# A change to a kernel

A Trainium2 kernel in Tile for eight cores. Each change is traced through the code before it is run; then its result is given, and at the end why.

## The inputs

From the reference program:

~~~python
D_MODEL = 1024
BATCH = 1
SEQ = 512
DEPTH = 2
HEAD_DIM = 64
NA_HEADS = 8
DIFF_HEADS = 4
GQA_Q_HEADS = 8
GQA_KV_HEADS = 2
BRANCH_WIDTH = 512
N_BRANCHES = 3
D_FF = 2816
GRID_W = 64
NA_WIN_ROWS = 8
NA_WIN_COLS = 16
WINDOW = 128
BLOCK = 128
T5_BUCKETS = 32
T5_MAX_DIST = 128
T5_HEADS = DIFF_HEADS + GQA_Q_HEADS
NEG_INF = -1e30
EPS = 1e-6
PROJ_SPLITS = (
    NA_HEADS * HEAD_DIM, NA_HEADS * HEAD_DIM, NA_HEADS * HEAD_DIM,
    DIFF_HEADS * 2 * HEAD_DIM, DIFF_HEADS * 2 * HEAD_DIM, DIFF_HEADS * 2 * HEAD_DIM,
    GQA_Q_HEADS * HEAD_DIM, GQA_KV_HEADS * HEAD_DIM, GQA_KV_HEADS * HEAD_DIM,
)
W_IN_COLS = sum(PROJ_SPLITS)
PROJ_OFFSETS = tuple(sum(PROJ_SPLITS[:i + 1]) for i in range(len(PROJ_SPLITS) - 1))
kernel_name = "hybrid_parallel_gated_encoder"
_drawn_inputs = setup_float32
def setup_float32(seed: int = 0) -> dict:
    key = jax.random.key(0)
    ks = jax.random.split(key, 16)
    def nrm(k, shape, scale):
        return jax.random.normal(k, shape, jnp.float32) * scale
    return {
        "x": nrm(ks[0], (BATCH, SEQ, D_MODEL), 1.0),
        "w_in": nrm(ks[1], (DEPTH, D_MODEL, W_IN_COLS), D_MODEL ** -0.5),
        "w_branch": nrm(ks[2], (DEPTH, N_BRANCHES, BRANCH_WIDTH, D_MODEL), BRANCH_WIDTH ** -0.5),
        "w_gate": nrm(ks[3], (DEPTH, D_MODEL, N_BRANCHES * D_MODEL), D_MODEL ** -0.5),
        "b_gate": nrm(ks[4], (DEPTH, N_BRANCHES * D_MODEL), 0.02),
        "w_o": nrm(ks[5], (DEPTH, D_MODEL, D_MODEL), D_MODEL ** -0.5),
        "norm_g": 1.0 + nrm(ks[6], (DEPTH, 3, D_MODEL), 0.02),
        "final_g": 1.0 + nrm(ks[7], (D_MODEL,), 0.02),
        "ffn_w_gate": nrm(ks[8], (DEPTH, 2, D_MODEL, D_FF), D_MODEL ** -0.5),
        "ffn_w_up": nrm(ks[9], (DEPTH, 2, D_MODEL, D_FF), D_MODEL ** -0.5),
        "ffn_w_down": nrm(ks[10], (DEPTH, 2, D_FF, D_MODEL), D_FF ** -0.5),
        "na_rpb": nrm(ks[11], (DEPTH, NA_HEADS, 2 * NA_WIN_ROWS - 1, 2 * NA_WIN_COLS - 1), 0.1),
        "diff_lambda": nrm(ks[12], (DEPTH, 4, HEAD_DIM), 0.1),
        "diff_subln_g": 1.0 + nrm(ks[13], (DEPTH, 2 * HEAD_DIM), 0.02),
        "gqa_sink": nrm(ks[14], (DEPTH, GQA_Q_HEADS), 0.5),
        "rel_bias_table": nrm(ks[15], (T5_BUCKETS, T5_HEADS), 0.1),
    }
def setup_float32(seed=0):
    import zlib
    import numpy as np
    out = dict(_drawn_inputs(seed))
    spreads = {}
    factors = {'b_gate': 8.0,
     'final_g': 2.855,
     'na_rpb': 6.242,
     'diff_lambda': 2.699,
     'diff_subln_g': 4.578,
     'gqa_sink': 8.0}
    for name, (base, spread) in spreads.items():
        noise = np.random.default_rng([zlib.crc32(name.encode()), seed]).standard_normal(out[name].shape)
        drawn = base * np.exp(spread * noise) if base else spread * noise
        out[name] = __import__('jax').numpy.asarray(drawn.astype(out[name].dtype))
    for name, factor in factors.items():
        out[name] = (out[name] * factor).astype(out[name].dtype)
    return out
def setup_inputs():
    return {k: jnp.asarray(v).astype(jnp.bfloat16) for k, v in setup_float32(0).items()}
~~~

## The kernel

This version passes the check below. Parts that the changes do not touch are left out, as marked.

~~~python
import math
import ml_dtypes
import numpy as np
from concourse import bass, mybir
BF = mybir.dt.bfloat16
F32 = mybir.dt.float32
ALU = mybir.AluOpType
ACT = mybir.ActivationFunctionType
GROUPS = [list(range(8))]
EPS = 1e-6
HT = 256
NEG = -1e30
# ... lines 13 to 32 left out
def _consts():
# ... lines 34 to 43 left out
    par = np.zeros((8, 2), np.float32)
    par[0::2, 0] = 1.0
    par[1::2, 1] = 1.0
    return np.eye(128).astype(bf), onehot, namask, par
def kernel(tc, ins, outs):
    nc = tc.nc
    v, sc, gp, te, sy = nc.vector, nc.scalar, nc.gpsimd, nc.tensor, nc.sync
# ... lines 51 to 65 left out
    ):
        def psum(dtype=F32, n=512):
            return pp.tile([128, n], dtype, tag="ps", name="ps")
        def bc_cols(ap, n):
            return ap.unsqueeze(1).broadcast_to([ap.shape[0], n, ap.shape[1]])
        xa = [sp.tile([128, 2, 1024], BF, tag=f"got{s}", bufs=1, name="xa") for s in range(2)]
# ... lines 72 to 76 left out
        ident = kp.tile([128, 128], BF, name="ident")
        sc.dma_start(out=ident[:], in_=d_ident[:, :])
        grow = kp.tile([8, 128], BF, name="grow")
        sc.dma_start(out=grow[:], in_=ins["norm_g"][0, 0].rearrange("(k p) -> k p", p=128))
        onehot = kp.tile([33, 1024], BF, name="onehot")
        sc.dma_start(out=onehot[:], in_=d_onehot[:, :])
        namask = kp.tile([128, 64], BF, name="namask")
        sc.dma_start(out=namask[:], in_=d_namask[:, :])
# ... lines 85 to 96 left out
        def load_ffn(l, i):
# ... lines 98 to 101 left out
            for c0, ws in ((0, gs), (352, us)):
                for q in range(0, 8, 2):
                    wdma(w[:, q : q + 2, c0 : c0 + 352], ws[:, q : q + 2, :])
# ... lines 105 to 121 left out
        par = kp.tile([128, 2], F32, name="par")
        sy.dma_start(out=par[:], in_=d_par[bass.ds(pid, 1), :].broadcast_to([128, 2]))
# ... lines 124 to 144 left out
        win, wgt, wac, wbb, wo = {}, {}, {}, {}, {}
        def load_attn(l, part):
            if part == 0:
                win[l] = wp.tile([128, 8, 768], BF, tag="win", name=f"win{l}")
            w, src = win[l], ins["w_in"][l]
            def col(c0, off, n):
                for k in range(0, 8, 512 // n):
                    wdma(
                        w[:, k : k + 512 // n, c0 : c0 + n],
# ... lines 154 to 195 left out
        ps = psum()
        for _ in range(8):
            te.matmul(ps[:], lhsT=ones[:], rhs=wake[:], start=True, stop=True)
        inv = kp.tile([8, 1], BF, name="inv")
        v.memset(inv[:], 1.0 / 1024)
        mhalf = kp.tile([128, 2], F32, name="mhalf")
        v.memset(mhalf[:], -0.5)
        scrap = kp.tile([128, 1], F32, name="scrap")
        def warm_table(func):
            sc.activation(scrap[:], mhalf[:, 0:1], func)
        warm_table(ACT.Silu)
        identf = kp.tile([128, 128], F32, name="identf")
        xres = [kp.tile([128, HT], F32, name=f"xres{s}") for s in range(2)]
        g32 = kp.tile([128, 7], F32, name="g32")
# ... lines 210 to 216 stand in the diff
            te.transpose(ps[:, 0:7], graw[:], ident[0:7, 0:7])
            v.tensor_copy(g32[:], ps[:, 0:7])
            v.tensor_scalar(hg32[:], g32[:], 0.5, None, ALU.mult)
            pt = psum(BF, 1024)
            for b in range(4):
                te.transpose(pt[:, b * 128 : (b + 1) * 128], xin[:, b, :], ident[:])
            for s in range(2):
                sc.copy(xres[s][:], pt[:, s * HT : (s + 1) * HT])
                next_xg(s, 1)
        def next_xg(s, gi):
            t = sp.tile([128, HT], F32, tag=f"xgo{s}", bufs=1, name="xgo")
            v.tensor_scalar(t[:], xres[s][:], g32[:, gi : gi + 1], None, ALU.mult)
            xgo[s] = t
        gk = kp.tile([128, 8], F32, name="gk")
        def first_g():
            ps = psum(BF, 1024)
            te.transpose(ps[:, 0:8], grow[:], ident[0:8, 0:8])
            v.tensor_copy(gk[:], ps[:, 0:8])
        def first(s):
            o = Half()
            def turn_x():
                o.bank = [psum(BF, 1024) for _ in range(2)]
                for k in range(8):
                    for b in range(2):
                        c0 = (k % 4) * HT + b * 128
                        te.transpose(
                            o.bank[k // 4][:, c0 : c0 + 128], xa[s][:, b, k * 128 : (k + 1) * 128], ident[:]
                        )
            def scale_x():
                o.xg = sp.tile([128, 8, HT], BF, tag=f"xg{s}", bufs=1, name="xg")
                for k in range(8):
                    src = o.bank[k // 4][:, (k % 4) * HT : (k % 4 + 1) * HT]
                    if k in (0, 1, 2, 4, 6):
                        v.tensor_scalar(o.xg[:, k, :], src, gk[:, k : k + 1], None, ALU.mult)
                    else:
                        sc.activation(o.xg[:, k, :], src, ACT.Copy, scale=gk[:, k : k + 1])
            def norm_x():
                ss = sp.tile([128, 2], F32, tag=f"rct{s}", bufs=1, name="ss")
                for b in range(2):
                    junk = sp.tile([128, 1024], BF, tag=f"yac{s}", bufs=1, name="junk")
                    sc.activation(junk[:], xa[s][:, b, :], ACT.Square, scale=1.0 / 32, accum_out=ss[:, b : b + 1])
                t = sp.tile([128, 2], F32, tag=f"rcu{s}", bufs=1, name="rcu")
# ... lines 259 to 265 stand in the diff
            with tc.collective(
                replica_groups=GROUPS, shared_outs=[d for d, *_ in items], sems=len(items), stream=stream
            ) as cc:
                incs = []
                for sem, (d, s_, mode, pat) in zip(cc.sems, items):
                    incs.append(cc.remote_dma_broadcast_einops(d, s_, remote_sem=sem, **{mode: pat}))
                for sem, inc, (d, *_) in zip(cc.sems, incs, items):
                    cc.wait_inc(sem, inc, acquire=[d])
        def send_x(s, gi, o, src):
            msg = sp.tile([128, HT], BF, tag=f"msg{s}", bufs=1, name="msg")
            v.scalar_tensor_tensor(msg[:], src, hg32[:, gi : gi + 1], xgo[s][:], ALU.mult, ALU.add)
            o.xg = sp.tile([128, 8, HT], BF, tag=f"xg{s}", bufs=1, name="xg")
            bcasts(f"x{s}", [(o.xg[:], msg[:], "repeat", "R p f -> S p R f")])
        def add_term(s, gi, o, src):
            v.scalar_tensor_tensor(xres[s][:], src, 0.5, xres[s][:], ALU.mult, ALU.add)
            o.sq = sp.tile([128, HT], BF, tag=f"sq{s}", bufs=1, name="sq")
            sc.activation(o.sq[:], xres[s][:], ACT.Square)
            o.later = lambda: next_xg(s, gi + 1)
        def send_q(s, o):
            ps = psum()
            te.matmul(ps[:, 0:HT], lhsT=ones[:], rhs=o.sq[:], start=True, stop=True)
            row = sp.tile([1, HT], BF, tag=f"row{s}", bufs=1, name="row")
            sc.copy(row[:], ps[0:1, 0:HT])
            o.sg = sp.tile([8, HT], BF, tag=f"sg{s}", bufs=1, name="sg")
            bcasts(f"q{s}", [(o.sg[:], row[:], "repeat", "R p f -> S (R p) f")])
        def rcol(s, o):
# ... lines 292 to 294 left out
            ps = psum()
            for b in range(2):
                te.matmul(
# ... lines 298 to 300 left out
            v.tensor_scalar(t[:], ps[:, 0:2], EPS, None, ALU.add)
# ... lines 302 to 304 left out
        def rdiag(s, rc):
            dg = sp.tile([128, HT], BF, tag=f"rdg{s}", bufs=1, name="rdg")
            for b in range(2):
                v.tensor_scalar(dg[:, b * 128 : (b + 1) * 128], ident[:], rc[:, b : b + 1], None, ALU.mult)
            return dg
        def rbc(s, dg):
            ps = psum()
            te.matmul(ps[:, 0:HT], lhsT=ones[:], rhs=dg[:], start=True, stop=True)
            r = sp.tile([128, HT], F32, tag=f"r{s}", name="r")
            sc.copy(r[:], ps[:, 0:HT])
            return r
        MS = (128, 128, 96)
        def reduce_mm(got):
            ps = psum()
            for r_ in range(8):
                te.matmul(ps[:, 0:HT], lhsT=ident[:], rhs=got[:, r_, :], start=r_ == 0, stop=r_ == 7)
            return ps
        def ffn_half(s, l, i, inp, pend, first_=False, last=False, during_down=None):
            w, d = wgu[l, i], wd[l, i]
            banks, gus, sis, acts = {}, {}, {}, {}
            def up(j, e):
                if e == 0:
                    banks[j] = psum()
                for k in range(8):
                    te.matmul(
# ... lines 330 to 335 left out
            def up_rest():
                banks[2] = psum()
                for k in range(8):
                    for b in range(2):
                        te.matmul(
# ... lines 341 to 347 left out
            def act_rest(rc):
                si = sp.tile([128, 2, 96], BF, tag=f"sr{s}", bufs=1, name="sr")
                t = sp.tile([128, 2, 96], BF, tag=f"tr{s}", bufs=1, name="tr")
                for b in range(2):
                    c0 = b * 192
                    sc.activation(si[:, b, :], banks[2][:, c0 : c0 + 96], ACT.Silu, scale=rc[:, b : b + 1])
                    v.scalar_tensor_tensor(
                        t[:, b, :], banks[2][:, c0 + 96 : c0 + 192], rc[:, b : b + 1], si[:, b, :], ALU.mult, ALU.mult
                    )
                return t
            def turn_rest(t):
                pt = psum(BF, 1024)
                for b in range(2):
                    te.transpose(pt[0:96, b * 128 : (b + 1) * 128], t[:, b, :], ident[:])
                a = sp.tile([128, HT], BF, tag=f"act{s}2", bufs=1, name="act")
                sc.copy(a[0:96], pt[0:96, 0:HT])
                acts[2] = a
            def gu(j):
                t = sp.tile([128, 2, HT], BF, tag=f"gu{s}", bufs=2, name="gu")
                v.tensor_tensor(t[:], banks[j][:].rearrange("p (e t) -> p e t", e=2), bc_cols(r[:], 2), ALU.mult)
                si = sp.tile([128, HT], BF, tag=f"si{s}", bufs=2, name="si")
                sc.activation(si[:], t[:, 0, :], ACT.Silu)
                gus[j], sis[j] = t, si
            def fin(j):
                a = sp.tile([128, HT], BF, tag=f"act{s}{j}", bufs=1, name="act")
                v.tensor_tensor(a[:], sis[j][:], gus[j][:, 1, :], ALU.mult)
                acts[j] = a
            if first_:
                up(0, 0)
                up(0, 1)
                up_rest()
                rc = rcol(s, inp)
            else:
# ... lines 381 to 413 stand in the diff
                        c0 = (2 * q + e) * 128
                        for j in js:
                            te.matmul(
                                db[q][:, e * HT : (e + 1) * HT],
                                lhsT=d[0 : MS[j], j, c0 : c0 + 128],
                                rhs=acts[j][0 : MS[j], :],
                                start=j == 2 and e == 0,
# ... lines 421 to 433 stand in the diff
                if q == 3:
                    v.tensor_copy(dst[:, 0:HT], db[q][:, 0:HT])
                    sc.copy(dst[:, HT:512], db[q][:, HT:512])
                elif q == 1:
                    v.tensor_copy(dst, db[q][:])
                else:
# ... lines 440 to 445 stand in the diff
            for b in range(2):
                db = [psum(), psum()]
                for j in (2, 0, 1):
                    for m in range(8):
                        te.matmul(
                            db[m // 4][:, (m % 4) * 128 : (m % 4 + 1) * 128],
                            lhsT=d[0 : MS[j], j, m * 128 : m * 128 + 128],
                            rhs=acts[j][0 : MS[j], b * 128 : (b + 1) * 128],
# ... lines 454 to 458 left out
                sc.copy(part[:, 0:4, :].rearrange("p e t -> p (e t)"), db[0][:])
                v.tensor_copy(part[:, 4:8, :].rearrange("p e t -> p (e t)"), db[1][:])
                got = sp.tile([128, 8, 128], BF, tag=f"md{b}", bufs=1, name="gotb")
                bcasts(f"a{b}", [(got[:], part[:], "rearrange", "R p S f -> S p R f")])
                gots.append(got)
            return gots
        def own_turned():
            t = sp.tile([128, 4, 128], F32, tag="sx", bufs=4, name="xt")
            ps = psum()
            for b in range(4):
                te.transpose(
# ... lines 470 to 473 left out
        def final_tail(xt, blocks, got, ch):
            o, n = Half(), len(blocks)
            def red():
                o.ps = psum()
                for b in range(n):
                    for r_ in range(8):
                        te.matmul(
                            o.ps[:, b * 128 : (b + 1) * 128],
                            lhsT=got[:, r_, b * 128 : (b + 1) * 128],
                            rhs=ident[:],
                            start=r_ == 0,
                            stop=r_ == 7,
                        )
            def upd():
                y = sp.tile([128, n, 128], F32, tag="gr", bufs=3, name="y")
                for b, t in enumerate(blocks):
                    v.scalar_tensor_tensor(
                        y[:, b, :], o.ps[:, b * 128 : (b + 1) * 128], 0.5, xt[:, t, :], ALU.mult, ALU.add
                    )
                o.msg_ = sp.tile([128, n * 65], F32, tag=f"ymsg{ch}", bufs=1, name="ymsg")
                v.tensor_tensor(
                    o.msg_[:, 0 : n * 64].bitcast(BF).rearrange("p (b f) -> p b f", b=n), y[:], bc_cols(gfr[:], n), ALU.mult
                )
                ss = o.msg_[:, n * 64 :]
                for b in range(n):
                    junk = sp.tile([128, 128], BF, tag="dsq", name="junk")
                    sc.activation(junk[:], y[:, b, :], ACT.Square, scale=1.0 / 32, accum_out=ss[:, b : b + 1])
                o.out = sp.tile([128, 8, n * 65], F32, tag=f"xg{ch}", bufs=1, name="out")
                bcasts(f"x{ch}", [(o.out[:], o.msg_[:], "repeat", "R p f -> S p R f")])
            def store():
                t = sp.tile([128, n], F32, tag=f"rcu{ch}", bufs=1, name="rf")
                ss = o.out[:, :, n * 64 :]
                v.tensor_reduce(t[:], ss.rearrange("p r b -> p b r"), mybir.AxisListType.X, ALU.add)
                t2 = sp.tile([128, n], F32, tag=f"rcv{ch}", bufs=1, name="rf2")
                gp.tensor_scalar(t2[:], t[:], EPS, None, ALU.add)
                rc = sp.tile([128, n], F32, tag=f"rc{ch}", name="rf3")
                gp.tensor_tensor(rc[:], t2[:], mhalf[:, 0:n], ALU.pow)
                for b, tb in enumerate(blocks):
                    res = sp.tile([128, 8, 128], BF, tag=f"yac{tb % 2}", bufs=1, name="res")
                    src = o.out[:, :, b * 64 : (b + 1) * 64].bitcast(BF)
                    v.tensor_scalar(res[:, 0:6, :], src[:, 0:6, :], rc[:, b : b + 1], None, ALU.mult)
                    sc.activation(res[:, 6:8, :], src[:, 6:8, :], ACT.Copy, scale=rc[:, b : b + 1])
# ... lines 516 to 522 stand in the diff
            o = Half()
# ... lines 524 to 538 stand in the diff
                add_term(s, gi, o, o.ps[:, 0:HT])
            def ssq():
                send_q(s, o)
            o.pre, o.red, o.msg, o.upd, o.ssq = pre, red, msg, upd, ssq
            return o
        nab, bdt, bgt, neglam, subs, hb, nsink, ebs, nraw = {}, None, None, {}, {}, {}, {}, {}, {}
        t5w = None
        def t5_vectors():
            for which, scr in ((0, scr_d), (1, scr_g)):
                vec = sp.tile([128, 1024], BF, tag=f"md{which}", bufs=1, name="vec")
                tb = tabs[:, which : which + 1].broadcast_to([33, 128])
                for hf in range(2):
                    ps = psum()
                    te.matmul(ps[:], lhsT=tb, rhs=onehot[:, hf * 512 : (hf + 1) * 512], start=True, stop=True)
                    sc.activation(vec[:, hf * 512 : (hf + 1) * 512], ps[:], ACT.Copy, scale=8.0)
                sy.dma_start(out=scr[0 : 128 * 1024].rearrange("(p j) -> p j", j=1024), in_=vec[:])
        def t5_load():
            nonlocal t5w, bgt
            t5w = sp.tile([128, 896], BF, tag="vt", bufs=1, name="bdw")
# ... lines 558 to 564 left out
        def t5_end():
            nonlocal bdt
            bdt = kp.tile([128, 768], BF, name="bdt")
            v.tensor_scalar(bdt[:], t5w[:, 128:896], par[:, 0:1], None, ALU.mult)
            v.scalar_tensor_tensor(bdt[:], t5w[:, 0:768], par[:, 1:2], bdt[:], ALU.mult, ALU.add)
# ... lines 570 to 574 left out
        def na_load(l):
            raw = sp.tile([128, 528], BF, tag="yb0" if l == 0 else "nraw1", bufs=1, name="nraw")
# ... lines 577 to 583 left out
        def na_end(l):
            nb = kp.tile([128, 15, 64], BF, name=f"nb{l}")
            for c0 in (0, 31, 62):
                n = min(31, 64 - c0)
                win_ = nraw[l][:, c0 : c0 + 465].rearrange("p (a b) -> p a b", b=31)[:, :, 0:n]
                v.scalar_tensor_tensor(
                    nb[:, :, c0 : c0 + n], win_, 8.0, bc_cols(namask[:, c0 : c0 + n], 15), ALU.mult, ALU.add
# ... lines 591 to 593 left out
            v.tensor_tensor(pr[:], lamw[:, l, 0:4:2, :], lamw[:, l, 1:4:2, :], ALU.mult)
            sm = kp.tile([128, 2], F32, tag="lamsm", name="lamsm")
            v.tensor_reduce(sm[:], pr[:], mybir.AxisListType.X, ALU.add)
            ex = kp.tile([128, 2], F32, tag="lamex", name="lamex")
            sc.activation(ex[:], sm[:], ACT.Exp)
            nl = kp.tile([128, 1], F32, name=f"neglam{l}")
            lam_init = 0.8 - 0.6 * math.exp(-0.3 * l)
            v.scalar_tensor_tensor(nl[:], ex[:, 1:2], -lam_init, ex[:, 0:1], ALU.add, ALU.subtract)
            neglam[l] = nl
            sg_ = kp.tile([128, 1], F32, name=f"subs{l}")
            v.tensor_scalar(sg_[:], subg[:, l : l + 1], 1.0 - lam_init, None, ALU.mult)
            subs[l] = sg_
            h_ = kp.tile([128, 3], F32, name=f"hb{l}")
            v.tensor_scalar(h_[:], bgr[:, l, :], 0.5, None, ALU.mult)
            hb[l] = h_
            ns = kp.tile([128, 1], F32, name=f"nsink{l}")
            v.tensor_scalar(ns[:], sinkr[:, l : l + 1], -1.0, None, ALU.mult)
# ... lines 611 to 614 left out
        def ttr(ps, bias, init, out_s):
            nm = sp.tile([128, 1], F32, tag="nm", bufs=16, name="nm")
            v.tensor_tensor_reduce(
                out=out_s, in0=ps, in1=bias, scale=-0.125, scalar=init, op0=ALU.add, op1=ALU.min, accum_out=nm[:]
            )
            return nm
        def expo(out_s, n, nm, tag):
            p = sp.tile([128, 512], BF, tag="p" + tag, bufs=3, name="p")
            den = sp.tile([128, 1], F32, tag="den", bufs=12, name="den")
            sc.activation(p[:, 0:n], out_s[:, 0:n], ACT.Exp, bias=nm[:], scale=-1.0, accum_out=den[:])
            return p, den
        def diag(den, extra=None):
            ri = sp.tile([128, 1], F32, tag="ri", bufs=12, name="ri")
            v.reciprocal(ri[:], den[:])
            dg = sp.tile([128, 128], BF, tag="dg", bufs=8, name="dg")
            if extra is None:
                v.tensor_scalar(dg[:], ident[:], ri[:], None, ALU.mult)
            else:
                v.tensor_scalar(dg[:], ident[:], ri[:], extra, ALU.mult, ALU.mult)
            return dg
        def turn(p, dg, nb_, tag, eng=None):
            pt = psum()
            for kt in range(nb_):
                te.matmul(
                    pt[:, kt * 128 : (kt + 1) * 128],
                    lhsT=p[:, kt * 128 : (kt + 1) * 128],
                    rhs=dg[:],
                    start=True,
                    stop=True,
                )
            pb = sp.tile([128, 512], BF, tag="pt" + tag, bufs=3, name="pt")
            (eng or sc.copy)(pb[:, 0 : nb_ * 128], pt[:, 0 : nb_ * 128])
# ... lines 647 to 713 stand in the diff
                    gbank[s, b] = psum()
                ps = gbank[s, b]
                for k in range(8) if part is None else range(4 * part, 4 * part + 4):
                    te.matmul(
                        ps[:, 0:HT], lhsT=wgt[l][:, k, b, :], rhs=inp[s].xg[:, k, :], start=k == 0, stop=k == 7
                    )
            def gate_out(s, b):
                gr = sp.tile([128, HT], F32, tag="gr", bufs=3, name="gr")
                v.tensor_tensor(gr[:], gbank[s, b][:, 0:HT], rs[s][:], ALU.mult)
                t_ = sp.tile([128, HT], F32, tag=f"tg{s}{b}", bufs=1, name="tg")
                sc.activation(t_[:], gr[:], ACT.Tanh, bias=hb[l][:, b : b + 1], scale=0.5)
                tg[s, b] = t_
            def one(out, lhsT, rhs):
                te.matmul(out, lhsT=lhsT, rhs=rhs, start=True, stop=True)
            def s_diff(out, s, c, k0, k1):
                one(out, qs[s][64 * c : 64 * c + 64, :], kd[64 * c : 64 * c + 64, k0:k1])
            def s_na(out, t, k0, k1):
                one(out, qa[t // 2][0:64, (t % 2) * 128 : (t % 2) * 128 + 128], kac[0:64, k0:k1])
            def s_gqa(out, t, k0, k1):
                one(out, qa[t // 2][64:128, (t % 2) * 128 : (t % 2) * 128 + 128], kac[64:128, k0:k1])
# ... lines 734 to 743 left out
            def turn_diff(e0, g0, e1_, g1, eng=None):
                pt = psum()
                for kt in range(4):
                    for c, (p, dg) in enumerate(((e0[0], g0), (e1_[0], g1))):
                        te.matmul(
# ... lines 749 to 754 left out
                ab = sp.tile([128, 512], BF, tag="ptd", bufs=2, name="ptd")
                (eng or sc.copy)(ab[:], pt[:])
                return ab
            def pv_diff(ab):
                po = psum()
                for kt in range(4):
                    te.matmul(
                        po[:, 0:128],
                        lhsT=ab[:, kt * 128 : (kt + 1) * 128],
                        rhs=vt[:, kt, 64:192],
# ... lines 765 to 768 left out
            def sub_norm(po):
                sq = sp.tile([128, 128], BF, tag="dsq", name="dsq")
                ss = sp.tile([128, 1], F32, tag="dss", name="dss")
                ob = sp.tile([128, 128], BF, tag="dob", name="dob")
                sc.copy(ob[:], po[:, 0:128])
                v.tensor_tensor_reduce(
                    out=sq[:], in0=po[:, 0:128], in1=ob[:], scale=1.0 / 128, scalar=EPS,
                    op0=ALU.mult, op1=ALU.add, accum_out=ss[:],
                )
                rd = sp.tile([128, 1], F32, tag="drd", name="drd")
                gp.tensor_tensor(rd[:], ss[:], mhalf[:, 0:1], ALU.pow)
                return ob, rd
            def sub_dd(rd):
                dd = sp.tile([128, 128], BF, tag="ddg", name="ddg")
                v.tensor_scalar(dd[:], ident[:], rd[:], None, ALU.mult)
                return dd
            def sub_send(s, ob, dd):
                pq = psum()
                te.matmul(pq[:, 0:128], lhsT=ob[:], rhs=dd[:], start=True, stop=True)
                dmsg = sp.tile([128, 128], BF, tag=f"dmsg{s}", bufs=1, name="dmsg")
                sc.activation(dmsg[:], pq[:, 0:128], ACT.Copy, scale=subs[l][:])
                yb = sp.tile([128, 8, 128], BF, tag=f"yb{s}", bufs=1, name="yb")
                bcasts(f"d{s}", [(yb[:], dmsg[:], "repeat", "R p f -> S p R f")])
                return yb
            def pv(py, half, b, pb, k0, nb_):
                r0, c0 = (0, 0) if half == 0 else (64, 192)
                for kt in range(nb_):
                    te.matmul(
                        py[r0 : r0 + 64, b * 128 : (b + 1) * 128],
                        lhsT=vt[:, k0 + kt, c0 : c0 + 64],
                        rhs=pb[:, kt * 128 : (kt + 1) * 128],
                        start=kt == 0,
                        stop=kt == nb_ - 1,
                    )
            def y_send(s, py):
                ymsg = sp.tile([128, HT], BF, tag=f"ymsg{s}", bufs=1, name="ymsg")
                sc.copy(ymsg[:], py[:, 0:HT])
# ... lines 806 to 812 stand in the diff
                        pa[:, 0:HT], lhsT=wac[l][0:64, r_, :], rhs=yac[0:64, r_, :], start=r_ == 0, stop=r_ == 7
                    )
                    te.matmul(
                        pc[:, 0:HT], lhsT=wac[l][64:128, r_, :], rhs=yac[64:128, r_, :], start=r_ == 0, stop=r_ == 7
                    )
                for h in range(4):
                    te.matmul(
                        pb_[:, 0:HT],
                        lhsT=wbb[l][:, h, :],
                        rhs=yb[:, 2 * h : 2 * h + 2, :].rearrange("p a b -> p (a b)"),
# ... lines 823 to 830 stand in the diff
                    if b == 2:
                        v.tensor_tensor(ms[0][:], ms[0][:], ms[1][:], ALU.add)
                mm = sp.tile([128, HT], BF, tag=f"mm{s}", bufs=1, name="mm")
                v.tensor_tensor(mm[:], ms[0][:], ms[2][:], ALU.add)
                md = sp.tile([128, 8, HT], BF, tag=f"md{s}", bufs=1, name="md")
                bcasts(f"m{s}", [(md[:], mm[:], "repeat", "R p f -> S p R f")])
                return md
            def out_mm(md):
                ps = psum()
                for r_ in range(8):
                    te.matmul(ps[:, 0:HT], lhsT=wo[l][:, r_, :], rhs=md[:, r_, :], start=r_ == 0, stop=r_ == 7)
# ... lines 842 to 866 stand in the diff
            nd0 = ttr(e1[:, 0:256], b_diff(0, 0, 256), BIG, xd[0][:, 0:256])
            nd1 = ttr(e2[:, 0:256], b_diff(0, 0, 256), BIG, xd[1][:, 0:256])
            eg0 = expo(sx_g[0], 257, ng0, "g")
            nn0 = ttr(e1[:, 256:512], b_na(0, 0, 256), BIG, xn[0][:, 0:256])
            nn1 = ttr(e3[:, 0:256], b_na(1, 0, 256), BIG, xn[1][:, 0:256])
            ng1 = ttr(e4[:, 0:256], b_gqa(1, 0, 256), nsink[l][:], sx_g[1][:, 0:256])
            gate_out(0, 0)
            proj(1)
# ... lines 875 to 882 stand in the diff
            s_na(l1[:, 256:512], 0, 256, 512)
            s_gqa(l2[:, 256:384], 1, 256, 384)
# ... lines 885 to 891 stand in the diff
            en0 = expo(xn[0], 512, nn0, "n")
            nn1 = ttr(l3[:, 0:256], b_na(1, 256, 512), nn1[:], xn[1][:, 256:512])
# ... lines 894 to 917 stand in the diff
            pv(py, 0, 1, tn1, 0, 4)
            pv(py, 1, 1, tg1, 0, 3)
            ps_d = [psum(), psum()]
            for c in range(2):
                s_diff(ps_d[c][:], 1, c, 0, 512)
            dd = sub_dd(rd)
            yac0 = y_send(0, py)
            yb0 = sub_send(0, ob, dd)
# ... lines 926 to 928 left out
            ed0 = expo(xd[0], 512, nd0, "d")
            ps_n, ps_g = [psum(), psum()], [psum(), psum()]
            s_na(ps_n[0][:], 2, 0, 512)
            s_gqa(ps_g[0][:, 0:384], 2, 128, 512)
            s_na(ps_n[1][:], 3, 0, 512)
            s_gqa(ps_g[1][:, 0:256], 3, 256, 512)
            nd1 = ttr(ps_d[1][:], b_diff(1, 0, 512), BIG, xd[1][:])
            ed1 = expo(xd[1], 512, nd1, "d")
            gate_out(0, 1)
# ... lines 938 to 965 stand in the diff
            pv(py, 1, 0, tg0, 1, 3)
            pv(py, 1, 1, tg1, 2, 2)
            dd = sub_dd(rd)
            yac1 = y_send(1, py)
# ... lines 970 to 986 stand in the diff
            ta = tail(0, gi, None, got)
            if between:
                between()
            got_b = ffn_half(1, l, i, cur[1], ta, during_down=during_down)
            return [ta, tail(1, gi, None, got_b)]
        def second():
            own_x()
            t5_vectors()
        first_g()
        cur = [first(0), first(1)]
        cur[0].red()
        cur[0].ssq()
        cur[0].upd()
# ... lines 1000 to 1006 left out
        warm_table(ACT.Exp)
# ... lines 1008 to 1012 left out
        for l in range(2):
# ... lines 1014 to 1021 left out
            if l == 0:
# ... lines 1023 to 1025 left out
                warm_table(ACT.Exp)
        got = ffn_half(0, 1, 1, cur[0], cur[1])
        xt = own_turned()
        fa = final_tail(xt, (0, 1), got, 0)
        gots = ffn_half(1, 1, 1, cur[1], fa, last=True)
        fb = [final_tail(xt, (2 + b,), gots[b], 1 - b) for b in range(2)]
        fb[0].red()
        fb[0].msg()
        fa.store()
        fb[1].red()
        fb[1].msg()
        fb[0].store()
        fb[1].store()
~~~

## The check

Each version is built for the chip and then run in the instruction-level simulator with its race detector on. The run must end, and the outputs must be finite and agree with the reference within bounds. A version can fail by a data race, a semaphore race, a deadlock, NaN or inf, wrong values, a read of memory that it has not written, or a refusal by the build. The simulator fills memory that was never written with NaN and refuses most reads of bytes that still belong to an earlier tile. Tile gives a tile its slot at its first write; tiles of one tag take their slots in the order in which the code first writes them, while other ready work may be reordered; a deadlock over slots is found when the kernel is built. The race detector takes semaphore waits and drains, with what follows from them, as order. Queue order serves between TensorE's matmuls and transposes, except in the row-tile case below; on another engine it does not order a compute instruction's write after an earlier compute instruction's read, whatever the distance. It also counts as data races, when nothing orders them, two engines on one PSUM bank and 32-partition quadrant, reads included; two matmuls from different row tiles of one tiling mode into one bank and quadrant; and two Pool instructions in which different Q7 cores both read or both write the same 16 partitions, the cores being counted from each operand's start partition. A wait on an engine's compute instruction covers its earlier compute instructions. Most reads of SBUF or PSUM bytes last written under another tensor's name are refused, padding included.

## Change 1, to the kernel above

~~~diff
--- before.py
+++ after.py
@@ -210,7 +210,10 @@
         hg32 = kp.tile([128, 7], F32, name="hg32")
         xgo = {}
         class Half:
-            pass
+            late = False
+            def nothing(self):
+                pass
+            early = pre = msg = upd = ssq = later = nothing
         def own_x():
             v.tensor_copy(identf[:], ident[:])
             ps = psum(BF, 1024)
@@ -259,7 +262,6 @@
                 gp.tensor_scalar(t[:], ss[:], EPS, None, ALU.add)
                 o.rc = sp.tile([128, 2], F32, tag=f"rc{s}", name="rc")
                 gp.tensor_tensor(o.rc[:], t[:], mhalf[:, 0:2], ALU.pow)
-            o.later = o.pre = o.msg = lambda: None
             o.red, o.upd, o.ssq = turn_x, scale_x, norm_x
             return o
         def bcasts(stream, items):
@@ -381,33 +383,34 @@
                 up_rest()
                 rc = rcol(s, inp)
                 up(0, 0)
+                if pend:
+                    pend.early()
                 up(0, 1)
             dg = rdiag(s, rc)
             tr = act_rest(rc)
-            if pend:
-                pend.pre()
+            late = pend is not None and pend.late
+            now = None if late else pend
+            if now:
+                now.pre()
             r = rbc(s, dg)
             up(1, 0)
             gu(0)
-            if pend:
-                pend.red()
+            if now:
+                now.red()
             turn_rest(tr)
             up(1, 1)
-            if pend:
-                pend.msg()
+            if now:
+                now.msg()
             fin(0)
-            if pend:
-                pend.upd()
+            if now:
+                now.upd()
             gu(1)
-            if pend:
-                pend.later()
+            if now:
+                now.later()
             if last:
                 fin(1)
-                if pend:
-                    pend.ssq()
                 return last_down(d, acts)
             db = [psum() for _ in range(4)]
-            first_mm = True
             for js in ((2, 0), (1,)):
                 for q in range(4):
                     for e in range(2):
@@ -421,13 +424,18 @@
                                 stop=j == 1,
                                 skip_group_check=True,
                             )
-                    if first_mm and q == 2:
-                        first_mm = False
+                    if js[0] == 2 and q == 2:
                         fin(1)
-                        if pend:
-                            pend.ssq()
+                        if now:
+                            now.ssq()
                         if during_down:
                             during_down()
+                if js[0] == 2 and late:
+                    pend.red()
+                    pend.msg()
+                    pend.upd()
+            if late:
+                pend.ssq()
             part = sp.tile([128, 8, HT], BF, tag=f"part{s}", bufs=1, name="part")
             for q in range(4):
                 dst = part[:, 2 * q : 2 * q + 2, :].rearrange("p e t -> p (e t)")
@@ -440,6 +448,8 @@
                     sc.copy(dst, db[q][:])
             got = sp.tile([128, 8, HT], BF, tag=f"got{s}", bufs=1, name="got")
             bcasts(f"a{s}", [(got[:], part[:], "rearrange", "R p S f -> S p R f")])
+            if late:
+                pend.later()
             return got
         def last_down(d, acts):
             gots = []
@@ -516,7 +526,6 @@
                     sy.dma_start(
                         out=outs[0][0, tb * 128 : tb * 128 + 128, :], in_=res[:].rearrange("p r f -> p (r f)")
                     )
-            o.later = o.pre = o.upd = o.ssq = lambda: None
             o.red, o.msg, o.store = red, upd, store
             return o
         def tail(s, gi, mm, got=None):
@@ -524,15 +533,16 @@
             def pre():
                 if got is None:
                     return
-                o.t4 = sp.tile([128, 4, HT], BF, tag=f"yac{s}", bufs=1, name="t4")
-                v.tensor_tensor(o.t4[:], got[:, 0:4, :], got[:, 4:8, :], ALU.add)
+                t4 = sp.tile([128, 4, HT], BF, tag=f"yac{s}", bufs=1, name="t4")
+                v.tensor_tensor(t4[:], got[:, 0:4, :], got[:, 4:8, :], ALU.add)
+                t2 = sp.tile([128, 2, HT], F32, tag="gr2", bufs=1, name="t2")
+                v.tensor_tensor(t2[:], t4[:, 0:2, :], t4[:, 2:4, :], ALU.add)
+                t1 = sp.tile([128, HT], F32, tag="ptd", bufs=2, name="t1")
+                v.tensor_tensor(t1[:], t2[:, 0, :], t2[:, 1, :], ALU.add)
+                o.ps = t1
             def red():
                 if got is None:
                     o.ps = mm()
-                    return
-                o.ps = psum()
-                for r_ in range(4):
-                    te.matmul(o.ps[:, 0:HT], lhsT=ident[:], rhs=o.t4[:, r_, :], start=r_ == 0, stop=r_ == 3)
             def msg():
                 send_x(s, gi, o, o.ps[:, 0:HT])
             def upd():
@@ -647,67 +657,64 @@
             return pb
         def attention(l, inp, pend, next_gi):
             w = win[l]
-            kac = sp.tile([128, 512], BF, tag="kac", bufs=1, name="kac")
-            kd = sp.tile([128, 512], BF, tag="kd", bufs=1, name="kd")
+            kk = sp.tile([128, 2, 512], BF, tag="kk", bufs=1, name="kk")
+            kd, kac = kk[:, 0, :], kk[:, 1, :]
             vt = sp.tile([128, 4, 256], BF, tag="vt", bufs=1, name="vt")
             qa, qs, rs, rcs, b1s, b2s = {}, {}, {}, {}, {}, {}
             tg = {}
-            def proj_part(s, bank, c0, e):
+            def proj_part(s, bank, half, c0):
                 for k in range(8):
                     te.matmul(
-                        bank[:, e * HT : (e + 1) * HT],
-                        lhsT=w[:, k, c0 + e * 128 : c0 + e * 128 + 128],
+                        bank[:, half * HT : (half + 1) * HT],
+                        lhsT=w[:, k, c0 : c0 + 128],
                         rhs=inp[s].xg[:, k, :],
                         start=k == 0,
                         stop=k == 7,
                     )
             def proj(s, pend=None):
                 b2s[s], b1s[s] = psum(), psum()
-                proj_part(s, b2s[s], 256, 1)
-                proj_part(s, b1s[s], 0, 1)
+                proj_part(s, b2s[s], 0, 384)
+                proj_part(s, b2s[s], 1, 128)
                 rcs[s] = rcol(s, inp[s])
+                proj_part(s, b1s[s], 0, 256)
                 dg = rdiag(s, rcs[s])
-                proj_part(s, b2s[s], 256, 0)
                 if pend:
-                    proj_part(s, b1s[s], 0, 0)
+                    proj_part(s, b1s[s], 1, 0)
                     pend.pre()
                 rs[s] = rbc(s, dg)
                 if not pend:
-                    proj_part(s, b1s[s], 0, 0)
-            def keep_kd(s):
-                v.tensor_tensor(kd[:, s * HT : (s + 1) * HT], b2s[s][:, HT:512], rs[s][:], ALU.mult)
-            def keep_kac(s):
-                v.tensor_tensor(kac[:, s * HT : (s + 1) * HT], b1s[s][:, HT:512], rs[s][:], ALU.mult)
-            def keep_qd(s):
-                q = sp.tile([128, HT], BF, tag=f"qd{s}", bufs=1, name="qd")
-                v.tensor_tensor(q[:], b2s[s][:, 0:HT], rs[s][:], ALU.mult)
+                    proj_part(s, b1s[s], 1, 0)
+            def keep_k(s):
+                v.tensor_tensor(
+                    kk[:, :, s * HT : (s + 1) * HT],
+                    b2s[s][:].rearrange("p (e t) -> p e t", e=2),
+                    bc_cols(rs[s][:], 2),
+                    ALU.mult,
+                )
+            def keep_q(s):
+                q = sp.tile([128, 2, HT], BF, tag=f"q{s}", bufs=1, name="q")
+                v.tensor_tensor(
+                    q[:], b1s[s][:].rearrange("p (e t) -> p e t", e=2), bc_cols(rs[s][:], 2), ALU.mult
+                )
+                qa[s] = q[:, 1, :]
                 return q
             def pick_qd(s, q):
                 q0 = sp.tile([128, 128], BF, tag=f"q0{s}", bufs=1, name="q0")
-                v.tensor_scalar(q0[:], q[:, 0:128], par[:, 0:1], None, ALU.mult)
+                v.tensor_scalar(q0[:], q[:, 0, 0:128], par[:, 0:1], None, ALU.mult)
                 qs[s] = sp.tile([128, 128], BF, tag=f"qs{s}", bufs=1, name="qs")
-                v.scalar_tensor_tensor(qs[s][:], q[:, 128:256], par[:, 1:2], q0[:], ALU.mult, ALU.add)
-            def keep_qa(s):
-                qa[s] = sp.tile([128, HT], BF, tag=f"qac{s}", bufs=1, name="qac")
-                v.tensor_tensor(qa[s][:], b1s[s][:, 0:HT], rs[s][:], ALU.mult)
-            bvs = {}
+                v.scalar_tensor_tensor(qs[s][:], q[:, 0, 128:256], par[:, 1:2], q0[:], ALU.mult, ALU.add)
             def values(s, bs=(0, 1)):
-                if s not in bvs:
-                    bvs[s] = psum()
-                bv = bvs[s]
                 for b in bs:
+                    bv = psum()
                     for k in range(8):
                         te.matmul(
-                            bv[:, b * 256 : (b + 1) * 256],
+                            bv[:, 0:256],
                             lhsT=inp[s].xg[:, k, b * 128 : (b + 1) * 128],
                             rhs=w[:, k, 512:768],
                             start=k == 0,
                             stop=k == 7,
                         )
-                for b in bs:
-                    sc.activation(
-                        vt[:, 2 * s + b, :], bv[:, b * 256 : (b + 1) * 256], ACT.Copy, scale=rcs[s][:, b : b + 1]
-                    )
+                    sc.activation(vt[:, 2 * s + b, :], bv[:, 0:256], ACT.Copy, scale=rcs[s][:, b : b + 1])
             gbank = {}
             def gate(s, b, part=None):
                 if part in (None, 0):
@@ -806,7 +813,7 @@
                 yac = sp.tile([128, 8, HT], BF, tag=f"yac{s}", bufs=1, name="yac")
                 bcasts(f"y{s}", [(yac[:], ymsg[:], "repeat", "R p f -> S p R f")])
                 return yac
-            def branches(s, yac, yb):
+            def branch_mm(s, yac, yb):
                 pa, pc, pb_ = psum(), psum(), psum()
                 for r_ in range(8):
                     te.matmul(
@@ -823,8 +830,10 @@
                         start=h == 0,
                         stop=h == 3,
                     )
+                return pa, pc, pb_
+            def merge(s, br):
                 ms = []
-                for b, ps in ((0, pa), (2, pc), (1, pb_)):
+                for b, ps in zip((0, 2, 1), br):
                     m_ = sp.tile([128, HT], F32, tag=f"m{b}", name="m")
                     v.scalar_tensor_tensor(m_[:], tg[s, b][:], 1.0, ps[:, 0:HT], ALU.add, ALU.mult)
                     ms.append(m_)
@@ -842,25 +851,24 @@
                 return ps
             proj(0, pend)
             pend.red()
-            keep_kd(0)
+            keep_k(0)
             pend.msg()
             pend.upd()
             values(0)
-            pick_qd(0, keep_qd(0))
-            keep_kac(0)
-            keep_qa(0)
+            q_ = keep_q(0)
+            pick_qd(0, q_)
             for t in range(4):
                 n = GK[t][1] - GK[t][0]
                 v.tensor_copy(sx_g[t][:, n : n + 1], nsink[l][:])
             pend.ssq()
             gate(0, 0)
             e1, e2, e3, e4 = psum(), psum(), psum(), psum()
+            s_gqa(e2[:, 256:512], 0, 0, 256)
             s_diff(e1[:, 0:256], 0, 0, 0, 256)
             s_diff(e2[:, 0:256], 0, 1, 0, 256)
             s_na(e1[:, 256:512], 0, 0, 256)
-            s_gqa(e2[:, 256:512], 0, 0, 256)
+            s_gqa(e4[:, 0:256], 1, 0, 256)
             s_na(e3[:, 0:256], 1, 0, 256)
-            s_gqa(e4[:, 0:256], 1, 0, 256)
             xd = [score_tile("sxd") for _ in range(2)]
             xn = [score_tile("sxn") for _ in range(2)]
             ng0 = ttr(e2[:, 256:512], b_gqa(0, 0, 256), nsink[l][:], sx_g[0][:, 0:256])
@@ -875,8 +883,7 @@
             gg0 = diag(eg0[1])
             pend.later()
             tg0 = turn(eg0[0], gg0, 2, "g")
-            keep_kd(1)
-            keep_kac(1)
+            keep_k(1)
             l1, l2, l3 = psum(), psum(), psum()
             s_diff(l1[:, 0:256], 0, 0, 256, 512)
             s_diff(l2[:, 0:256], 0, 1, 256, 512)
@@ -885,7 +892,6 @@
             s_na(l3[:, 0:256], 1, 256, 512)
             nd0 = ttr(l1[:, 0:256], b_diff(0, 256, 512), nd0[:], xd[0][:, 256:512])
             ed0 = expo(xd[0], 512, nd0, "d")
-            values(1, (0,))
             nd1 = ttr(l2[:, 0:256], b_diff(0, 256, 512), nd1[:], xd[1][:, 256:512])
             ed1 = expo(xd[1], 512, nd1, "d")
             nn0 = ttr(l1[:, 256:512], b_na(0, 256, 512), nn0[:], xn[0][:, 256:512])
@@ -894,24 +900,23 @@
             en1 = expo(xn[1], 512, nn1, "n")
             ng1 = ttr(l2[:, 256:384], b_gqa(1, 256, 384), ng1[:], sx_g[1][:, 256:384])
             eg1 = expo(sx_g[1], 385, ng1, "g")
-            values(1, (1,))
+            values(1)
             gate(0, 1)
             gd0 = diag(ed0[1])
-            qd1 = keep_qd(1)
+            q_ = keep_q(1)
             gd1 = diag(ed1[1], neglam[l][:])
             gn0 = diag(en0[1])
             td = turn_diff(ed0, gd0, ed1, gd1, v.tensor_copy)
             tn0 = turn(en0[0], gn0, 4, "n")
             gn1 = diag(en1[1])
-            pick_qd(1, qd1)
+            gg1 = diag(eg1[1])
             gate(0, 2, 0)
             pod = pv_diff(td)
-            gg1 = diag(eg1[1])
             tn1 = turn(en1[0], gn1, 4, "n", v.tensor_copy)
             tg1 = turn(eg1[0], gg1, 3, "g")
             ob, rd = sub_norm(pod)
+            pick_qd(1, q_)
             gate(0, 2, 1)
-            keep_qa(1)
             py = psum()
             pv(py, 1, 0, tg0, 0, 2)
             pv(py, 0, 0, tn0, 0, 4)
@@ -938,28 +943,29 @@
             nn0 = ttr(ps_n[0][:], b_na(2, 0, 512), BIG, xn[0][:])
             en0 = expo(xn[0], 512, nn0, "n")
             gate(1, 0)
-            gd0 = diag(ed0[1])
+            gate_out(0, 2)
             nn1 = ttr(ps_n[1][:], b_na(3, 0, 512), BIG, xn[1][:])
             en1 = expo(xn[1], 512, nn1, "n")
-            gate_out(0, 2)
             gate(1, 1)
+            gd0 = diag(ed0[1])
             gd1 = diag(ed1[1], neglam[l][:])
+            br = branch_mm(0, yac0, yb0)
             ng0 = ttr(ps_g[0][:, 0:384], b_gqa(2, 128, 512), nsink[l][:], sx_g[2][:, 0:384])
             eg0 = expo(sx_g[2], 385, ng0, "g")
+            md0 = merge(0, br)
             td = turn_diff(ed0, gd0, ed1, gd1)
             gn0 = diag(en0[1])
             ng1 = ttr(ps_g[1][:, 0:256], b_gqa(3, 256, 512), nsink[l][:], sx_g[3][:, 0:256])
             eg1 = expo(sx_g[3], 257, ng1, "g")
             gn1 = diag(en1[1])
-            tn0 = turn(en0[0], gn0, 4, "n", v.tensor_copy)
+            tn0 = turn(en0[0], gn0, 4, "n")
+            gg0 = diag(eg0[1])
             pod = pv_diff(td)
-            gg0 = diag(eg0[1])
-            md0 = branches(0, yac0, yb0)
+            tn1 = turn(en1[0], gn1, 4, "n", v.tensor_copy)
             gg1 = diag(eg1[1])
-            tn1 = turn(en1[0], gn1, 4, "n")
             tg0 = turn(eg0[0], gg0, 3, "g")
+            ob, rd = sub_norm(pod)
             tg1 = turn(eg1[0], gg1, 2, "g")
-            ob, rd = sub_norm(pod)
             py = psum()
             pv(py, 0, 0, tn0, 0, 4)
             pv(py, 0, 1, tn1, 0, 4)
@@ -970,17 +976,20 @@
             yb1 = sub_send(1, ob, dd)
             gate_out(1, 0)
             gate_out(1, 1)
-            gate(1, 2)
-            gate_out(1, 2)
-            warm_table(ACT.Silu)
             t0 = tail(0, next_gi, lambda: out_mm(md0))
             t0.red()
             t0.msg()
             t0.upd()
             t0.later()
-            md1 = branches(1, yac1, yb1)
+            gate(1, 2)
             t0.ssq()
-            t1 = tail(1, next_gi, lambda: out_mm(md1))
+            gate_out(1, 2)
+            warm_table(ACT.Silu)
+            t1 = tail(1, next_gi, lambda: out_mm(t1.md))
+            t1.late = True
+            def early():
+                t1.md = merge(1, branch_mm(1, yac1, yb1))
+            t1.early = early
             return [t0, t1]
         def ffn(l, i, cur, pend, gi, between=None, during_down=None):
             got = ffn_half(0, l, i, cur[0], pend, first_=l == 0 and i == 0)
~~~

### Trace

1. Hunks in order.
 - `Half`: class defaults `late`, `early`, `pre`, `msg`, `upd`, `ssq`, `later`. `first` and `final_tail` drop their lambdas.
 - `ffn_half`: calls `pend.early()`, splits `now`/`late`, runs the late red/msg/upd/ssq around the down matmuls, and `later` after the `a{s}` broadcast.
 - `tail.pre`: sums `got` on VectorE through `yac{s}`, new tag `gr2` (2 KiB) and `ptd`.
 - `attention`: `kac`/`kd` become `kk`; `qd`/`qac` become `q{s}`; `proj` columns are re-paired; `values` takes a bank per block.
 - `branches` splits into `branch_mm` and `merge`.
 - Order of scores, turns, gates and tail changes; `t1.early` carries the second half's merge into the FFN.

2. Do the defaults bind? `nothing(self)` is a class function, so `pend.early()` passes the instance. `o.red, o.msg, o.store` and similar are instance attributes without self. `first` sets red, upd and ssq and gets no-op `later`, `pre` and `msg`, as its lambdas gave. `final_tail` sets red and msg; the removed `pend.ssq()` under `last` was a no-op for `fa`. `tail` gets `later` from `add_term`, which runs in `upd`, before either `now.later()` or `pend.later()`. Closed.

3. Column pairing. Before, `b2s` held w 256:384 (qd) in half 0 and 384:512 (kd) in half 1; `b1s` held 0:128 (qa) and 128:256 (kac). After: `proj_part(s, b2s[s], 0, 384)` is kd and `(…, 1, 128)` is kac. `kd, kac = kk[:, 0, :], kk[:, 1, :]` matches `keep_k`. `b1s` half 0 is 256 (qd), half 1 is 0 (qa); `q[:, 0, …]` feeds `pick_qd`, `qa[s] = q[:, 1, :]`. Every consumer gets the same columns.

4. Accumulation. Does the second `start=True` in a bank lose the first group? The PSUM page says `first_mm` clears written bits, not data; half 0 has finished its k=7 before half 1 starts. In `values` each bank has one group. In `ffn_half`, `early` falls between `up(0,0)` and `up(0,1)` but uses its own tiles. The late `out_mm` falls between the db passes `(2,0)` and `(1,)`, in a fifth bank. No open group is cleared.

5. Operands. `keep_k`: in0 PSUM [128,2,256], in1 SBUF broadcast by `bc_cols`, out `kk[:, :, s*256:…]`, also [128,2,256]; one PSUM input. `keep_q` has the same form. In `pre`, `t4[:,0:2]+t4[:,2:4]` gives [128,2,256] F32, then `t1` [128,256] F32; `o.ps[:, 0:HT]` is now SBUF, legal for `scalar_tensor_tensor`. Sum: got 8 blocks → 4 → 2 → 1, the same terms the identity matmul added.

6. Unwritten reads of `kk`? First scores read columns 0:256 of both rows, written by `keep_k(0)`. `s_diff(l1…, 256, 512)` comes after `keep_k(1)`, which writes 256:512 of both. `qs[1]` is written by `pick_qd(1, q_)` before `s_diff(ps_d[c][:], 1, …)`; `qa[1]` by `keep_q(1)` before `s_na(…, 2, …)`. Closed.

7. Row tiles. `e1` gets `s_diff` c=0 and `s_na` (rows 0:64); `e2` gets c=1 and `s_gqa` (rows 64:128); `e3` only `s_na`, `e4` only `s_gqa`. `branch_mm` puts rows 0:64 in `pa`, 64:128 in `pc`. No bank mixes row tiles.

8. PSUM slots: can a ninth live bank wait on itself? The pool line is left out; the 2 KiB tiles allow at most eight.
 - First stretch: `gate(0,0)` plus e1–e4 is 5, all e's read before `proj(1)` in the code.
 - Middle: `b1s[1]`, l1–l3; the l's are read before `values(1)`, and `b1s[1]` ends at `keep_q(1)`, earlier than before.
 - Second half: gates (0,1),(0,2) 2, `ps_d` 2, `ps_n` 2, `ps_g` 2 is 8; `gate(1,0)` then waits for a slot that the preceding `nd1` or `gate_out(0,1)` frees. At `branch_mm(0)`: `ps_g` 2, gates (1,0),(1,1) 2, pa/pc/pb_ 3, total 7; `ps_n` was read by `nn0`, `nn1`. After `merge` three free up before `turn_diff`.
 - `ffn_half`: banks[2], banks[0], pa/pc/pb_ is 5 (rcol's bank already read). Down: db 4, `out_mm` 1, then the `send_q` bank. No wait depends on a later first write.

9. SBUF slots with one buffer. `yac1` is received at the end of attention and read last in `early`, inside `ffn_half(0)`. The next `yac1` writer is `t4` in the next `tail(1).pre`, or after the last attention `res` in `fa.store()`, later. `yac0` is taken by `ta.pre` in `ffn_half(1)`, after `branch_mm(0)`. `ptd` is 1024 bytes either way; `t1` is last read in `upd`, before the next `ptd` writer, `ab`. `tg1b` survive until `merge(1)` and are rewritten only in the next attention. `m{b}`: `merge(0)` has finished in code order. `xg1` is rewritten by the late `send_x` after `gate(1,2)` has read the old one. `xgo1` is read by `send_x`, replaced by `next_xg` at the end. `q{s}` gives tags `q0`,`q1`; `pick_qd` uses `q00`,`q01`; no clash. `dg`: six in the second half, at most eight.

10. Weights. `early` reads `wac[l]`, `wbb[l]` one phase later. If the next layer's tiles of a shared single-slot tag were first written between attention and the FFN, the slot could not free before `early`'s reads, and the build would find a deadlock if those reads depended on that write or on work behind it. Those loads and calls are left out. What is printed: `wo[l]` was already read in `ffn_half(0)` through t1's `out_mm`, and `between`/`during_down` run only after that half's merge. The point stays open, without evidence of failure.

11. Late data flow. `early` sets `t1.md`; `pend.red()` calls `out_mm(t1.md)` afterwards. `msg` reads `xgo[1]`, `upd` makes `o.sq`, `ssq` sends `q1` before `ffn_half(1)` calls `rcol(1, inp)`, and `o.xg` exists by then. Could a broadcast wait across cores? All eight cores run the same order: m1, x1, q1, a0; none needs a later one. Is the `l == 0, i == 0` branch without `early` harmful? There pend is `first(1)`, not late.

12. Space: `kk` 2 KiB replaces two 1 KiB tiles, `q{s}` 1 KiB replaces 512+512; only `gr2` grows, by 2 KiB. The full total cannot be formed.

13. New accesses (`merge` reading `branch_mm` banks, `pre`'s chain on VectorE) all go through tile handles, for which Tile draws the waits; the broadcast acquires `md` before `out_mm`. The riskiest move is t1's deferred merge with its retained `yac1`, `yb1` and `tg`; the slot order in step 9 closes it, save for the unseen weight loads. The forecast is a pass.

Verdict before the run: it passes the check (chance of passing: 79 in 100).

### Result

The version passed the check.

## Why change 1 passed

A near version deadlocked:

~~~text
concourse.bass_interp.DeadlockException: Deadlock detected!
Tile kk_663 (needed by I-719, InstTensorTensor from kernel.py::688) is waiting for a slot of tag 'kk' (without tag= or offset=, a tile's tag is its name) of pool 'work' (bufs=1); all of that tag's slots are held by t1_713.
Tile win1_1315 (needed by I-1316, InstDMACopy from kernel.py::87) is waiting for a slot of tag 'win' of pool 'wts' (bufs=1); all of that tag's slots are held by win0_230.
If the tiles on a line above must be live at the same time, raise bufs= for their tag or give some of them another tag.
[cut]
~~~

From that version to this one:

~~~diff
--- before.py
+++ after.py
@@ -538,5 +538,5 @@
                 t2 = sp.tile([128, 2, HT], F32, tag="gr2", bufs=1, name="t2")
                 v.tensor_tensor(t2[:], t4[:, 0:2, :], t4[:, 2:4, :], ALU.add)
-                t1 = sp.tile([128, HT], F32, tag="kk", bufs=1, name="t1")
+                t1 = sp.tile([128, HT], F32, tag="ptd", bufs=2, name="t1")
                 v.tensor_tensor(t1[:], t2[:, 0, :], t2[:, 1, :], ALU.add)
                 o.ps = t1
~~~

The tightest place is the slot for `t1` in `tail.pre`. In attention, `proj(0, pend)` calls `pend.pre()`, which writes `t1`. After `rbc` and `pend.red()`, which issues nothing for this tail, comes `keep_k(0)`, which first writes `kk`. Only then come `pend.msg()` and `pend.upd()`, which read `t1` through `o.ps`.

The near version gave `t1` `tag="kk", bufs=1`. The message shows the outcome: kk_663, needed by the `InstTensorTensor` I-719, waits while t1_713 holds the only slot. Since `t1` is written before `keep_k(0)` and last read after it, `keep_k(0)` waits on a slot that later code must free. Likely the scheduler could not issue those later VectorE reads past the blocked write; the message does not say why. The win1_1315 line is likely a consequence: win0_230 cannot be released while the first layer's attention stands still.

The rule comes from the message and Tile's slot handling: a single slot serves a new tile only after every reader of the old one.

Here `tag="ptd", bufs=2` keeps the two apart. The other `ptd` writer printed, `ab` in `turn_diff`, is first written well after `pend.upd()`, so `t1` can be freed without waiting on it. Both tiles take 1024 bytes per partition: 256 F32 values against 512 BF.

On a chip. No chip run of this version is shown, and a pass in the simulator leaves that open.

The trace in hindsight. Step 9 decided it with "`t1` is last read in `upd`, before the next `ptd` writer, `ab`", though the last step named the deferred merge as riskier. It names only `ab`: for the `t1` of `ta`, the next `ptd` writer in code order is the `t1` of the other tail, which is also written after `ta.upd()`.

Step 8 is false in one count: gates 2, `ps_d` 2, `ps_n` 2, `ps_g` 2 "is 8". `ed0 = expo(xd[0], 512, nd0, "d")` stands before `ps_n`, so `ps_d[0]` was already read for `nd0` and 7 banks are live in code order. The `nd0` line itself is left out. The wait that step 8 draws from the count, at `gate(1, 0)`, does not follow either: 7 live banks leave an eighth.

Step 10 rested on left-out weight loads; the pass settles that no build deadlock arises from reading `wac[l]` and `wbb[l]` later. The pass also settles the slot questions of step 8 and the space total that step 12 could not form.

To carry over. When a temporary is moved to a single-slot tag shared with another tile, and `manual_schedule` fixes the order of the engine that uses both, check that its last read comes, in code order, before that tile's first write; here `msg` and `upd` follow `keep_k(0)`, so `kk` was unusable and `ptd` was not.
